# A change to a kernel

A Trainium2 kernel in Tile. Each change is traced through the code before it is run; then its result is given, and at the end why.

## The inputs

From the reference program:

~~~python
D_MODEL = 1024
BATCH = 1
SEQ = 1024
DEPTH = 1
DEC_BATCH = 8
DEC_SEQ = 4
PAST_LEN = 8192
PAGE_SIZE = 128
D_SSM = D_MODEL
SSM_HEAD_DIM = 64
SSM_HEADS = D_SSM // SSM_HEAD_DIM
SSM_GROUPS = 2
SSM_STATE = 128
SSM_CONV = 4
SSM_CHUNK = 128
D_XBC = D_SSM + 2 * SSM_GROUPS * SSM_STATE
D_POOL = D_MODEL
POOL_WINDOWS = (2, 4, 8, 16)
POOL_GROUPS = len(POOL_WINDOWS)
POOL_GROUP_DIM = D_POOL // POOL_GROUPS
POOL_HIST = max(POOL_WINDOWS) - 1
D_MIX = D_SSM + D_POOL
D_IN_PROJ = D_SSM + D_XBC + SSM_HEADS + D_POOL
N_MEM = 256
MEM_HEADS = 4
MEM_HEAD_DIM = D_MODEL // MEM_HEADS
D_FF = 2816
FFN_CONV = 3
EPS = 1e-6
kernel_name = 'ssd_multiscale_pool_hybrid_decoder_step'
~~~

The reference program's inputs, by name, type and shape:

~~~text
x_prompt: float32 [1, 1024, 1024]
x_sample: float32 [8, 4, 1024]
mem_prompt: float32 [1, 256, 1024]
state_ssm: float32 [1, 8, 16, 64, 128]
state_ssm_conv: float32 [1, 8, 3, 1536]
state_pool: float32 [1, 8, 15, 1024]
state_ffn_conv: float32 [1, 8, 2, 5632]
cache_mem_k: float32 [1, 8, 256, 4, 256]
cache_mem_v: float32 [1, 8, 256, 4, 256]
norm_mix: float32 [1, 1024]
w_in: float32 [1, 1024, 3600]
ssm_conv_w: float32 [1, 4, 1536]
ssm_conv_b: float32 [1, 1536]
ssm_dt_bias: float32 [1, 16]
ssm_a_log: float32 [1, 16]
ssm_d: float32 [1, 16]
ssm_norm: float32 [1, 1024]
w_pool: float32 [1, 4, 256, 256]
pool_scale: float32 [1, 1024]
w_out: float32 [1, 2048, 1024]
norm_mem: float32 [1, 1024]
norm_memkv: float32 [1, 1024]
w_mq: float32 [1, 1024, 1024]
w_mk: float32 [1, 1024, 1024]
w_mv: float32 [1, 1024, 1024]
w_mo: float32 [1, 1024, 1024]
norm_ffn: float32 [1, 1024]
w_up: float32 [1, 1024, 5632]
ffn_conv_w: float32 [1, 3, 5632]
ffn_conv_b: float32 [1, 5632]
w_down: float32 [1, 2816, 1024]
final_norm: float32 [1024]
~~~

## The kernel

This version passes the check below. Parts that the changes do not touch are left out, as marked.

~~~python
from collections import deque
from contextlib import ExitStack
import concourse.bass as bass
import concourse.tile as tile
from concourse import mybir
F32 = mybir.dt.float32
F32R = mybir.dt.float32r
AF = mybir.ActivationFunctionType
ALU = mybir.AluOpType
AX = mybir.AxisListType
NOSYNC = mybir.DependencyInfo(mybir.DependencyClass.NoSync, mybir.DependencyReason.SCHED_ONLY)
P = 128
D = 1024
KT = 8
TP = 1024
TS = 32
R3 = 3 * TS
T = TP + TS
TH = T // 2
HB = TH // 2
BW = 352
NB = 3
H = 16
NMEM = 256
DFF = 2816
NJ = DFF // P
EPS = 1e-6
WARM = 6
LOADS = "kxkxxkxkxkxxvxvvvvv"
KV_TICKS = (6, 9, 18, 28, 36, 44, 57, 62, 64, 66, 67, 68, 73, 77)
SQ_TICKS = (14, 23, 28, 37, 44, 50, 54, 59)
XS_TICKS = (70, 72, 74, 77, 80, 83, 86, 89)
SQ_POOL = (1, 3)
KV_LD = (8, 9, 10, 14, 15)
KV_POOL = (5, 11, 13)
XL_POOL = (1, 3, 5, 7)
MN_TICK = 20
MN_STEP = 12
XN_TICK = 63
XN_LAG = 6
VZ = "ppzppzpzpzpzpzzz"
SSD_EVERY = 3
SSD_PACE = 1.6
SAMPLE_EVERY = 2
GATE_EVERY = 1.5
FOLD_EVERY = 1.2
WINDOWS = (2, 4, 8, 16)
AHEAD = 1
UP_AHEAD = 5
CONV_EVERY = 3
NPRE = 4
RL_LAG = 7
XBC_ORDER = (8, 10, 0, 1, 2, 3, 9, 11, 4, 5, 6, 7)
UP_CUTS = ((0, 528), (528, 800), (800, 1104))
LB = ((0, 400), (400, 400))
FOLD_LAG = 1
JGROUPS = [(0, 3), (3, 6), (6, 9), (9, 12), (12, 15), (15, 18), (18, 22)]
PAR_COLS = {}
_n = 0
for _name, _w in (("norm_mix", 8), ("norm_mem", 8), ("norm_memkv", 8), ("norm_ffn", 8), ("final", 8),
                  ("ssm_norm", 8), ("pool_scale", 8), ("ssm_d", 8), ("cw", 48), ("cb", 12),
# ... lines 62 to 64 left out
NPAR = _n
CST_COLS = {"ident": 0, "ones": 128, "U": 256, "Us": 384, "Sb": 480, "bm": 576, "mask": 584, "inv": 840}
NCST = 840 + 64
def body(ctx, tc, A):
    nc = tc.nc
    strict = [False]
    class InOrder:
        def __init__(self, eng):
            self.eng, self.last = eng, None
        def __getattr__(self, name):
            fn = getattr(self.eng, name)
            def call(*args, **kwargs):
                i = fn(*args, **kwargs)
                if strict[0] and self.last is not None:
                    tc.add_manual_dep(i.ins, self.last, NOSYNC, reason="program order")
                if strict[0] != "after":
                    self.last = i.ins.name
                return i
            return call
    V, S, G, PE, DQ = [InOrder(e) for e in (nc.vector, nc.scalar, nc.gpsimd, nc.tensor, nc.sync)]
    gate = [None]
    marks = {}
    def dma(out, in_, after=None):
        d = DQ.dma_start(out, in_)
        after = after or gate[0]
        if after is not None:
            tc.add_manual_dep(d.ins, after.name, NOSYNC, reason="load order")
        return d
    cp = ctx.enter_context(tc.tile_pool(name="cp", bufs=1))
    sp = ctx.enter_context(tc.tile_pool(name="sp", bufs=32))
    tp = ctx.enter_context(tc.tile_pool(name="tp", bufs=4))
    wp = ctx.enter_context(tc.tile_pool(name="wp", bufs=3))
    mp = ctx.enter_context(tc.tile_pool(name="mp", bufs=2))
    early = ExitStack()
    lp = early.enter_context(tc.tile_pool(name="lp", bufs=3))
    pms = ctx.enter_context(tc.tile_pool(name="pms", bufs=2, space=bass.MemoryType.PSUM))
    wide = ExitStack()
    pmm = [None]
    def psum_mode(banks):
        wide.close()
        pmm[0] = wide.enter_context(tc.tile_pool(name="pmm", bufs=6 // banks, space=bass.MemoryType.PSUM))
    cst = cp.tile([P, 256], F32, name="cst")
    par = cp.tile([P, NPAR], F32, name="par")
    ident = cst[:, 0:128]
    ones = cst[:, 128:256]
    def pc(name, i, n=1):
        o = PAR_COLS[name] + i
        return par[:, o:o + n]
    def stile(dt=F32, w=T):
        return sp.tile([P, w], dt, tag="S", name="s")
    def ttile():
        return tp.tile([P, 1191], F32, tag="T", name="t")
    def ldtile():
        return lp.tile([P, T], F32, tag="ld", name="ld")
    def mmtile():
        return pmm[0].tile([P, NB, 512], F32, tag="mm", name="mm")
    def hmtile():
        return pmm[0].tile([P, 2, 512], F32, tag="hm", name="hm")
    def mbtile():
        return pmm[0].tile([P, 512], F32, tag="mb", name="mb")
    def mstile():
        return pms.tile([P, 512], F32, tag="ms", name="ms")
    scr = {
# ... lines 128 to 132 left out
        "x1": tc.dram_tile([8, P, T], F32, name="scr_x1"),
        "acc": tc.dram_tile([8, 2, P, TH], F32, name="scr_acc"),
    }
    steps, sources, issue = [], [], {}
    ready = deque()
    raws = {}
    at = [0]
    late = {}
    def wtile():
        return wp.tile([P, 512], F32, tag="wr", name="wr")
    def stmp():
        return late["ws"].tile([P, 512], F32, tag="ws", name="ws")
    def load(i):
        if i in raws:
            return
        src, alloc = sources[i]
        raw = alloc()
        w = 1
        for d in src.shape[1:]:
            w *= d
        dst = raw[:, :w]
        dma(dst if len(src.shape) == 2 else dst.rearrange("p (k o) -> p k o", k=src.shape[1]), src)
        raws[i] = (raw, w)
    def source(src, step, ahead, alloc=wtile):
        sources.append((src, alloc))
        issue.setdefault(max(0, step - ahead), []).append(len(sources) - 1)
        return len(sources) - 1
    def prep():
        n = at[0]
        at[0] += 1
        steps[n]()
        for i in issue.get(n, ()):
            load(i)
    def wsplit(raw, w):
        hi = wp.tile([P, 512], F32R, tag="wh", name="wh")
        S.activation(hi[:, :w], raw[:, :w], AF.Copy)
        lo = wp.tile([P, 512], F32R, tag="wl", name="wl")
        V.tensor_tensor(lo[:, :w], raw[:, :w], hi[:, :w].bitcast(F32), op=ALU.subtract)
        ready.append((hi, lo, w))
    def plain(i):
        load(i)
        wsplit(*raws[i])
    def plains(srcs):
        for src in srcs:
            i = source(src, len(steps), AHEAD)
            steps.append(lambda i=i: plain(i))
    def up_part(j, n):
        return A["w_up"][2 * j + 2 - int(n[1]), int(n[2]) - 1]
    def paired(j, between):
        q, ids = {}, {}
        def get(n):
            load(ids[n])
            q[n] = raws[ids[n]][0]
        def adds():
            for n in ("a11", "a21", "a22"):
                get(n)
            for n, x, y, op in (("s1", "a21", "a22", ALU.add), ("s2", "s1", "a11", ALU.subtract)):
                q[n] = stmp()
                V.tensor_tensor(q[n], q[x], q[y], op=op)
            V.tensor_tensor(q["a21"], q["a11"], q["a21"], op=ALU.subtract)
        def one(n):
            if n == "s2":
                get("a12")
                q["s4"] = stmp()
                V.tensor_tensor(q["s4"], q["a12"], q["s2"], op=ALU.subtract)
            wsplit(q[n], 512)
        steps.insert(len(steps) - 1, adds)
        n0 = len(steps) - 2
        for n, ahead in (("a11", UP_AHEAD), ("a21", UP_AHEAD - 1), ("a22", UP_AHEAD - 2), ("a12", UP_AHEAD - 3)):
            ids[n] = source(up_part(j, n), n0, ahead, wtile if n == "a11" else stmp)
        for n in ("a11", "s2", "s1", "s4", "a21", "a22", "a12"):
            if j >= NPRE or n not in ("a11", "a12"):
                steps.append(lambda n=n: one(n))
            plains(between[:1])
            between = between[1:]
        plains(between)
    plains(A["w_in"][m, h] for m in range(28) for h in range(2))
    plains(scr["wop"][4 * h:4 * h + 4, :, m * P:(m + 1) * P].rearrange("k p o -> p k o")
           for m in range(8) for h in range(2))
    for nm in ("w_out_y", "w_mq", "w_mo", "w_mo"):
        plains(A[nm][m, h] for m in range(8) for h in range(2))
    plains(up_part(j, n) for j in range(NPRE) for n in ("a11", "a12"))
    ffn_order = []
    for gi, (j0, j1) in enumerate(JGROUPS):
        for j in range(j0, j1):
            mixed = gi > 0 and j == j0 + 1
            ffn_order.append((j, gi - 1 if mixed else None))
            paired(j, [A["w_dn"][gi - 1, m] for m in range(8)] if mixed else [])
    def next_unit():
        while len(ready) < 2 and at[0] < len(steps):
            prep()
        return ready.popleft()
    cur = [None, 0]
    def next_block():
        if cur[0] is None or cur[1] >= cur[0][2]:
            cur[0], cur[1] = next_unit(), 0
        hi, lo, _ = cur[0]
        c = cur[1]
        cur[1] = c + P
        return hi[:, c:c + P], lo[:, c:c + P]
    bgs = []
    hooks = []
    def tick():
        for hk in list(hooks):
            hk[0] -= 1
            if hk[0] <= 0:
                hooks.remove(hk)
                hk[1]()
        if bgs:
            b = bgs[0]
            b[1] += 1
            if b[1] >= b[2]:
                b[1] -= b[2]
                if next(b[0], 0) == 0:
                    bgs.pop(0)
    def later(n, fn):
        hooks.append([n, fn])
    def background(gen, every):
        bgs.append([gen, 0, every])
    def pace(every):
        if bgs:
            bgs[0][2] = every
    def drain():
        while bgs:
            while next(bgs[0][0], 0) != 0:
                pass
            bgs.pop(0)
    def mm_full(nk, xh, xl):
        ps = mmtile()
        for k in range(nk):
            whi, wlo = next_block()
            for pi, (w, x) in enumerate(((whi, xh[k]), (whi, xl[k]), (wlo, xh[k]))):
                for b in range(NB):
                    PE.matmul(ps[:, b, :BW], lhsT=w, rhs=x[:, b * BW:(b + 1) * BW],
                              start=(k == 0 and pi == 0), stop=(k == nk - 1 and pi == 2))
            tick()
        return ps
    def v3(t):
        return t[:, :T].rearrange("p (b n) -> p b n", b=NB)
    def split(src, w=T, scale=None, dst=None):
        hi, lo = dst or (stile(F32R), stile(F32R))
        if scale is None:
            S.activation(hi[:, :w], src, AF.Copy)
            V.tensor_tensor(lo[:, :w], src, hi[:, :w].bitcast(F32), op=ALU.subtract)
        else:
            S.activation(hi[:, :w], src, AF.Identity, scale=scale)
            V.scalar_tensor_tensor(lo[:, :w], src, scale, hi[:, :w].bitcast(F32),
                                   op0=ALU.mult, op1=ALU.subtract)
        return hi, lo
    def sq_add(sq, src, first, w=T, eng=None):
        if first:
            S.activation(sq[:, :w], src, AF.Square)
        else:
            t = ttile()
            S.activation(t[:, :w], src, AF.Square)
            (eng or V).tensor_tensor(sq[:, :w], sq[:, :w], t[:, :w], op=ALU.add)
    def norm_cols(sq, w, n, after=None):
        nt = (w + P - 1) // P
        su = mp.tile([P, 16], F32, tag="nsu", name="nsu")
        if w % P:
            V.memset(su, float(n))
        for c0 in range(0, nt, 4):
            c1 = min(c0 + 4, nt)
            ps = mstile()
            for c in range(c0, c1):
                wc = min(P, w - c * P)
                i_ = PE.transpose(ps[:wc, (c - c0) * P:(c - c0 + 1) * P], sq[:, c * P:c * P + wc], ident)
                if after is not None:
                    tc.add_manual_dep(i_.ins, after.name, NOSYNC, reason="order")
            nf = c1 - c0 - (1 if w < c1 * P else 0)
            if nf:
                V.tensor_reduce(su[:, c0:c0 + nf], ps[:, :nf * P].rearrange("p (c f) -> p c f", c=nf),
                                axis=AX.X, op=ALU.add)
            if c0 + nf < c1:
                wc = w - (c1 - 1) * P
                V.tensor_reduce(su[:wc, c1 - 1:c1], ps[:wc, nf * P:(nf + 1) * P], axis=AX.X, op=ALU.add)
        return norm_rs(su[:, :nt], nt, n)
    def norm_rs(su, nt, n):
        v = mp.tile([P, 16], F32, tag="nv", name="nv")
        V.tensor_scalar(v[:, :nt], su, 1.0 / n, EPS, op0=ALU.mult, op1=ALU.add)
        s = mp.tile([P, 16], F32, tag="ns", name="ns")
        S.activation(s[:, :nt], v[:, :nt], AF.Sqrt)
        r0 = mp.tile([P, 16], F32, tag="nr0", name="nr0")
        V.reciprocal(r0[:, :nt], s[:, :nt])
        t = mp.tile([P, 16], F32, tag="nt", name="nt")
        V.tensor_tensor(t[:, :nt], r0[:, :nt], r0[:, :nt], op=ALU.mult)
        V.scalar_tensor_tensor(t[:, :nt], t[:, :nt], -0.5, v[:, :nt], op0=ALU.mult, op1=ALU.mult)
        r = mp.tile([P, 16], F32, tag="nr", name="nr", bufs=3)
        V.scalar_tensor_tensor(r[:, :nt], t[:, :nt], 1.5, r0[:, :nt], op0=ALU.add, op1=ALU.mult)
        return r
    def bc_cols(r, w, out):
        c = 0
        while c * P < w:
            ps = mstile()
            c0 = c
            wsum = 0
            while c < c0 + 4 and c * P < w:
                wc = min(P, w - c * P)
                PE.transpose(ps[:, wsum:wsum + wc], r[:wc, c:c + 1].to_broadcast([wc, P]), ident[:wc, :wc])
                wsum += wc
                c += 1
            V.tensor_copy(out[:, c0 * P:c0 * P + wsum], ps[:, :wsum])
    def norm_bc(sq, w=T, n=D):
        r = norm_cols(sq, w, n)
        rb = lp.tile([P, T], F32, tag="rbc", name="rbc", bufs=1)
        bc_cols(r, w, rb)
        return rb
    def sq_tile():
        return lp.tile([P, T], F32, tag="sq", name="sq", bufs=1)
    xpool_cm = tc.tile_pool(name="xa", bufs=1)
    xa = xpool_cm.__enter__()
    cst2 = xa.tile([P, NCST - 256], F32, name="cst2")
    def cc(name, w, rows=P):
        o = CST_COLS[name] - 256
        return cst2[:rows, o:o + w]
    umat = cc("U", 128)
    dtp = xa.tile([P, 4, 9, H], F32, name="dtp")
    dt_t, de_t, acs_t, cd_t = [dtp[:, i] for i in range(4)]
    chist = xa.tile([P, 12, 8, 3], F32, name="chist")
    warm = lp.tile([P, T], F32, tag="rbc", name="warm", bufs=1)
# ... lines 353 to 355 left out
    ps = mbtile()
    for _ in range(WARM):
        PE.matmul(ps, lhsT=warm[:, :P], rhs=warm[:, :512], start=True, stop=True)
    strict[0] = True
    mraw = [ttile(), ttile()]
    dma(par, A["par"])
    dma(mraw[0][:, :1024], A["memT"][0])
    kv_w = deque()
    kv_q = deque()
    kv_src = [A["w_mk"][m] for m in range(8)] + [A["w_mv"][i] for i in range(8)]
    kv_n = [0]
    def kv_load():
        if kv_src:
            raw = ldtile() if 16 - len(kv_src) in KV_LD else stile()
            dma(raw[:, :1024], kv_src.pop(0))
            kv_w.append(raw)
    lows = []
    def flush():
        while lows:
            lows.pop(0)()
    def kv_weights():
        raw = kv_w.popleft()
        hi, lo = stile(F32R), stile(F32R)
        S.activation(hi[:, :1024], raw[:, :1024], AF.Copy)
        n = kv_n[0]
        kv_n[0] += 1
        def low():
            (G if n in KV_POOL else V).tensor_tensor(lo[:, :1024], raw[:, :1024], hi[:, :1024].bitcast(F32),
                                                     op=ALU.subtract)
            if n >= 8:
                kv_load()
# ... lines 387 to 389 left out
    def kv_get():
        while not kv_q:
            kv_weights()
        if len(kv_q) == 1:
            flush()
        return kv_q.popleft()
    mh, ml = [], []
    msq = []
    def mem_sq(i):
        t = ttile()
        S.activation(t[:, :1024], mraw[i][:, :1024], AF.Square)
        G.tensor_tensor(t[:, :512], t[:, :512], t[:, 512:1024], op=ALU.add)
        msq.append(t)
    def mem_sum():
        a, b = msq
        G.tensor_tensor(a[:, :512], a[:, :512], b[:, :512], op=ALU.add)
        G.tensor_tensor(rmb, a[:, :256], a[:, 256:512], op=ALU.add)
    def mem_split(i):
        hi, lo = stile(F32R), stile(F32R)
        for k in range(4):
            c = slice(k * 256, (k + 1) * 256)
            g = pc("norm_memkv", 4 * i + k)
            marks["mh"] = S.activation(hi[:, c], mraw[i][:, c], AF.Identity, scale=g).ins
            V.scalar_tensor_tensor(lo[:, c], mraw[i][:, c], g, hi[:, c].bitcast(F32),
                                   op0=ALU.mult, op1=ALU.subtract)
            mh.append(hi[:, c])
            ml.append(lo[:, c])
    xs = []
    def x_load():
        x = stile()
        dma(x[:, :T], A["xT"][len(xs)])
        xs.append(x)
# ... lines 422 to 437 left out
    rmb = xa.tile([P, 256], F32, name="rmb")
    mem_r = []
    xsq = []
    def x_sq(k):
        if k == 0:
            xsq.append(sq_tile())
        sq_add(xsq[0], xs[k][:, :T], k == 0, eng=G if k in SQ_POOL else V)
    hh, hl = [], []
    def x_split(k, rb):
        V.scalar_tensor_tensor(xs[k][:, :T], xs[k][:, :T], pc("norm_mix", k), rb[:, :T],
                               op0=ALU.mult, op1=ALU.mult)
        hi, lo = stile(F32R), stile(F32R)
        S.activation(hi[:, :T], xs[k][:, :T], AF.Copy)
        flush()
        lows.append(lambda: (G if k in XL_POOL else V).tensor_tensor(
            lo[:, :T], xs[k][:, :T], hi[:, :T].bitcast(F32), op=ALU.subtract))
        hh.append(hi)
        hl.append(lo)
    xr = []
    def x_bc():
        xr.append(lp.tile([P, T], F32, tag="rbc", name="rbc", bufs=1))
        bc_cols(xr[1], T, xr[2])
# ... lines 460 to 470 left out
    def k_out(m, ps):
        t = ko[m // 4]
        V.tensor_tensor(t[:, (m % 4) * 256:(m % 4 + 1) * 256], ps, rmb, op=ALU.mult)
        if m % 4 == 3:
            dma(A["o_k"][m - 3:m + 1].rearrange("t p m -> p t m"), t[:, :1024].rearrange("p (t m) -> p t m", t=4))
    for m in range(8):
        ps = mbtile()[:, :256]
        whi, wlo = kv_get()
# ... lines 479 to 515 left out
    wd = tp.tile([P, 1191], F32R, tag="T", name="wd")[:, :256].rearrange("p (k s h) -> p k s h", k=KT, s=2)
# ... lines 517 to 519 left out
    ps = mmtile()
    for k in range(KT):
        for pi, x in enumerate((hh[k], hl[k])):
# ... lines 523 to 529 left out
        ps = mstile()
# ... lines 531 to 537 left out
        ws = [w[:, i * 144:(i + 1) * 144] for i in range(8)]
        x, u, s, s2, pl, da, ea = ws[:7]
        def v9(a):
            return a.rearrange("p (c h) -> p c h", c=9)
# ... lines 542 to 550 left out
        V.tensor_scalar(s, u, 2.0, None, op0=ALU.add)
        V.reciprocal(s, s)
        V.tensor_tensor(s, s, u, op=ALU.mult)
        V.tensor_tensor(s2, s, s, op=ALU.mult)
# ... lines 555 to 557 left out
        V.scalar_tensor_tensor(pl, pl, 1.0, s, op0=ALU.add, op1=ALU.mult)
        V.tensor_scalar(x, x, 0.0, None, op0=ALU.max)
        dtf = dt_t.rearrange("p c h -> p (c h)")
        V.scalar_tensor_tensor(dtf, pl, 2.0, x, op0=ALU.mult, op1=ALU.add)
# ... lines 562 to 579 left out
        V.tensor_tensor(de_t, de_t, dt_t, op=ALU.mult)
        at = ttile()
# ... lines 582 to 593 left out
    def xbc_tile(f):
        ps = mm_full(KT, hh, hl)
        raw = ttile()
# ... lines 597 to 602 left out
        st = mp.tile([P, 27], F32, tag="cst27", name="cst27")
# ... lines 604 to 660 left out
    def ssd_group(c, g):
        l = slice(c * P, (c + 1) * P)
        Bf, Cf = xb[8 + g], xb[10 + g]
        ps = mstile()
        PE.transpose(ps[:, 0:P], Bf[:, l], ident)
        PE.matmul(ps[:, P:2 * P], lhsT=Bf[:, l], rhs=Cf[:, l], start=True, stop=True)
        btm = xa.tile([P, P], F32, tag="btm", name="btm", bufs=2)
        S.activation(btm, ps[:, 0:P], AF.Copy)
        cbm = xa.tile([P, P], F32, tag="cbm", name="cbm", bufs=2)
        V.tensor_tensor(cbm, ps[:, P:2 * P], umat, op=ALU.mult)
        grp[g] = (btm, cbm)
    def ssd_load(c, g, hf):
        h0 = 8 * g + 4 * hf
        at = stile()
        dma(at[:, 0:512].rearrange("p (h l) -> p h l", h=4),
            scr["acs"][h0:h0 + 4, c * P:(c + 1) * P].partition_broadcast(P))
        return at
    def ssd_pre(c, g, hf, at):
# ... lines 679 to 684 left out
        ps = mstile()
        for i in range(2):
            PE.transpose(ps[:, i * P:(i + 1) * P], xb[h0 // 2 + i][:, l], ident)
        xd = xa.tile([P, 2, 4, 64], F32, tag="xd", name="xd", bufs=2)
# ... lines 689 to 699 left out
        S.activation(am, am, AF.Exp, scale=-1.0 if hf else 1.0)
        V.tensor_tensor(am, am, cbm.unsqueeze(1).to_broadcast([P, 4, P]), op=ALU.mult)
# ... lines 702 to 705 left out
        py = mstile()
# ... lines 707 to 731 left out
    def ssd_sample():
# ... lines 733 to 737 left out
        def rep3(i):
            return xr[:, i * R3:(i + 1) * R3]
        yield
        yield
        ps = mstile()
# ... lines 743 to 765 left out
        xst = tp.tile([P, 1191], F32R, tag="T", name="xst")
# ... lines 767 to 773 left out
        cdx = xa.tile([P, 16, 8], F32, name="cdx")
# ... lines 775 to 781 left out
        V.tensor_scalar(msc, msc, 0.0, None, op0=ALU.min)
# ... lines 783 to 786 left out
        e4 = xa.tile([P, 4], F32, name="e4")
# ... lines 788 to 862 left out
        ps = mm_full(KT, hh, hl)
        raw = ttile()
# ... lines 865 to 872 left out
        gi = f // 2
# ... lines 874 to 876 left out
        lo = 0
# ... lines 878 to 893 left out
    def z_tile(f):
        ps = mm_full(KT, hh, hl)
        t = ttile()
        S.activation(v3(t), ps[:, :, :BW], AF.Silu)
        dma(scr["z"][f], t[:, :T])
# ... lines 899 to 908 left out
        hi, lo = split(t[:, :T])
# ... lines 910 to 912 left out
    def gate_group(g):
# ... lines 914 to 925 left out
        rb = lp.tile([P, T], F32, tag="rbc", name="rbc", bufs=1)
# ... lines 927 to 933 left out
    def gate_all():
        yield from gate_group(0)
        yield from gate_group(1)
    background(gate_all(), GATE_EVERY)
    for m in range(8):
        ps = mm_full(KT, p2h, p2l)
# ... lines 940 to 948 left out
        ps = mm_full(KT, yh, yl)
# ... lines 950 to 954 left out
        hi, lo = split(t[:, :T], scale=pc("norm_mem", m))
# ... lines 956 to 959 left out
    xb_cm = tc.tile_pool(name="xat", bufs=1)
    xt = xb_cm.__enter__()
    qs = xt.tile([P, 8, TS], F32, name="qs")
    qh, ql = [], []
    for m in range(8):
        ps = mm_full(KT, hh, hl)
# ... lines 966 to 968 left out
        hi, lo = split(t[:, :T])
# ... lines 970 to 973 left out
    def sample_attn():
        maskt = xt.tile([P, 256], F32, name="maskt")
# ... lines 976 to 984 left out
        ps = mstile()
# ... lines 986 to 1027 left out
        os_ = xt.tile([P, 256], F32, name="os_")
# ... lines 1029 to 1033 left out
        for h in range(4):
            for dt2 in range(2):
                hi, lo = oh[2 * h + dt2], ol[2 * h + dt2]
                src = pt[:, dt2 * P + 32 * h:dt2 * P + 32 * h + 32]
                S.activation(hi[:, TP:T], src, AF.Copy)
                V.tensor_tensor(lo[:, TP:T], src, hi[:, TP:T].bitcast(F32), op=ALU.subtract)
        yield
    def softmax_rows(sc, n):
        mx = mp.tile([P, 2], F32, tag="mx", name="mx", bufs=3)
        V.tensor_reduce(mx[:, :n], sc, axis=AX.X, op=ALU.max)
        V.tensor_scalar(mx[:, :n], mx[:, :n], -1.0 / 16, None, op0=ALU.mult)
        p = xt.tile([P, 2, 256], F32, tag="p", name="p", bufs=4)
        sm = mp.tile([P, 2], F32, tag="smx", name="smx", bufs=3)
        for i in range(n):
            S.activation(p[:, i], sc[:, i], AF.Exp, scale=1.0 / 16, bias=mx[:, i:i + 1], accum_out=sm[:, i:i + 1])
        V.reciprocal(sm[:, :n], sm[:, :n])
        for i in range(n):
            V.tensor_scalar(p[:, i], p[:, i], sm[:, i:i + 1], None, op0=ALU.mult)
        return p
    kvs = {}
    def load_kv(h):
        kv = ldtile()
        dma(kv[:, 0:512].rearrange("p (t m) -> p t m", t=2), A["o_k"][2 * h:2 * h + 2].rearrange("t p m -> p t m"))
        dma(kv[:, 512:1024].rearrange("p (t m) -> p t m", t=2),
            A["o_v"][:, :, h * 256:(h + 1) * 256].rearrange("t p m -> p t m"))
        kvs[h] = split(kv[:, :1024], w=1024)
    def attn_scores(h, lb):
# ... lines 1061 to 1065 left out
        for q in range(2):
            ps = mbtile()
            for i in range(2):
                lt = slice(lb * 512 + (2 * q + i) * P, lb * 512 + (2 * q + i + 1) * P)
                n = 0
                for dt2 in range(2):
                    kc = slice(dt2 * 256, dt2 * 256 + 256)
                    for a, b_ in ((qh, kvh), (qh, kvl), (ql, kvh)):
                        PE.matmul(ps[:, i * 256:(i + 1) * 256], lhsT=a[2 * h + dt2][:, lt], rhs=b_[:, kc],
# ... lines 1075 to 1078 left out
    def attn_tr(h, lb, pts):
        pth, ptl = stile(F32R), stile(F32R)
        for mt in range(2):
            ps = mbtile()
            for q in range(2):
                for i in range(2):
                    o = (2 * q + i) * P
                    PE.transpose(ps[:, o:o + P], pts[q][:, i, mt * P:(mt + 1) * P], ident)
            c = slice(mt * 512, (mt + 1) * 512)
            S.activation(pth[:, c], ps, AF.Copy)
            V.tensor_tensor(ptl[:, c], ps, pth[:, c].bitcast(F32), op=ALU.subtract)
        return pth, ptl
    def attn_out(h, lb, pth, ptl):
        kvh, kvl = kvs[h]
        for dt2 in range(2):
            ps = mbtile()
            n = 0
            for mt in range(2):
                vc = slice(512 + mt * 256 + dt2 * P, 512 + mt * 256 + (dt2 + 1) * P)
                c = slice(mt * 512, (mt + 1) * 512)
                for a, b_ in ((kvh, pth), (kvh, ptl), (kvl, pth)):
                    PE.matmul(ps, lhsT=a[:, vc], rhs=b_[:, c], start=(n == 0), stop=(n == 5))
                    n += 1
            oc = slice(lb * 512, (lb + 1) * 512)
            hi, lo = oh[2 * h + dt2], ol[2 * h + dt2]
            S.activation(hi[:, oc], ps, AF.Copy)
            V.tensor_tensor(lo[:, oc], ps, hi[:, oc].bitcast(F32), op=ALU.subtract)
    psum_mode(1)
    background(sample_attn(), 1)
    aun = [(h, lb) for h in range(4) for lb in range(2)]
    load_kv(0)
    st = attn_scores(0, 0)
    tick()
    for u, (h, lb) in enumerate(aun):
        if lb == 0 and h < 3:
            load_kv(h + 1)
        if u + 1 < len(aun):
            st2 = attn_scores(*aun[u + 1])
        pt_ = attn_tr(h, lb, st)
        tick()
        attn_out(h, lb, *pt_)
        st = st2
    drain()
    psum_mode(3)
    xb_cm.__exit__(None, None, None)
    early.close()
    sx = ctx.enter_context(tc.tile_pool(name="sx", bufs=4))
    late["ws"] = ctx.enter_context(tc.tile_pool(name="ws", bufs=6))
    qp = ctx.enter_context(tc.tile_pool(name="qp", bufs=3))
    lh, rh = slice(0, TH), slice(TH, T)
    psum_mode(2)
    sq = stile()
    xs = [stile() for _ in range(8)]
    hs = [None] * 8
    rb = stile()
    def v2(t):
        return t.rearrange("p (b n) -> p b n", b=2)
    def parts(hi, lo, raw):
        S.activation(hi, raw, AF.Copy)
        V.tensor_tensor(lo, raw, hi.bitcast(F32), op=ALU.subtract)
    def scaled(m, c):
        V.scalar_tensor_tensor(xs[m][:, c], xs[m][:, c], pc("norm_ffn", m), rb[:, c], op0=ALU.mult, op1=ALU.mult)
    def norm_half(c):
        r = norm_cols(sq[:, c], TH, D)
        yield
        bc_cols(r, TH, rb[:, c])
        yield
    def inputs_rh():
        yield
        yield from norm_half(rh)
        for m in range(8):
            scaled(m, rh)
            hs[m] = sx.tile([P, T], F32R, tag="S", name="s") if m < 4 else stile(F32R)
            parts(hs[m][:, rh], hs[m][:, lh], xs[m][:, rh])
            yield
            yield
    for c in (rh, lh):
        for m in range(8):
            t = ttile()
            dma(t[:, :TH], scr["x1"][m][:, c])
            ps = hmtile()
            for k in range(KT):
                if k % 4 == 0:
                    whi, wlo, _ = next_unit()
                wc = slice((k % 4) * P, (k % 4 + 1) * P)
                for pi, (w, x) in enumerate(((whi, oh[k]), (whi, ol[k]), (wlo, oh[k]))):
                    for b in range(2):
                        o = c.start + b * HB
                        PE.matmul(ps[:, b, :HB], lhsT=w[:, wc], rhs=x[:, o:o + HB],
                                  start=(k == 0 and pi == 0), stop=(k == KT - 1 and pi == 2))
                tick()
            V.tensor_tensor(v2(xs[m][:, c]), ps[:, :, :HB], v2(t[:, :TH]), op=ALU.add)
            dma(scr["acc"][m, c.start // TH], xs[m][:, c])
            u = sq if m == 0 else ttile()
            o = c if m == 0 else slice(0, TH)
            S.activation(u[:, o], xs[m][:, c], AF.Square)
            if m:
                G.tensor_tensor(sq[:, c], sq[:, c], u[:, o], op=ALU.add)
        if c is rh:
            background(inputs_rh(), 2)
    drain()
    act = {}
    xop = {"b11": [(t[:, rh], t[:, lh]) for t in hs[:4]], "b21": [(t[:, rh], t[:, lh]) for t in hs[4:]]}
    def inputs_lh():
        yield
        yield
        g = norm_half(lh)
        yield next(g)
        for _ in range(RL_LAG):
            yield
        yield next(g)
        ts = []
        for k in range(4):
            a, b, t = xs[k], xs[4 + k], ttile()
            scaled(k, lh)
            scaled(4 + k, lh)
            V.tensor_tensor(t[:, lh], a[:, lh], a[:, rh], op=ALU.subtract)
            V.tensor_tensor(t[:, rh], b[:, lh], t[:, lh], op=ALU.subtract)
            yield
            hi, lo = stile(F32R), stile(F32R)
            parts(hi[:, rh], lo[:, rh], t[:, rh])
            xop["t2"].append((hi[:, rh], lo[:, rh]))
            ts.append((hi[:, lh], lo[:, lh], t[:, lh]))
            G.tensor_tensor(b[:, rh], b[:, rh], t[:, rh], op=ALU.subtract)
            G.tensor_tensor(a[:, lh], b[:, lh], a[:, lh], op=ALU.subtract)
            yield
        for k in range(4):
            parts(*ts[k])
            xop["t1"].append(ts[k][:2])
            yield
        ts = []
        for k in range(4):
            hi, lo = stile(F32R), stile(F32R)
            ts.append((hi[:, rh], lo[:, rh], xs[k][:, lh]))
            parts(hi[:, lh], lo[:, lh], xs[4 + k][:, lh])
            xop["b22"].append((hi[:, lh], lo[:, lh]))
            yield
        for k in range(4):
            parts(*ts[k])
            xop["t3"].append(ts[k][:2])
            yield
        for k in range(4):
            if k % 2 == 0:
                hi, lo = stile(F32R), stile(F32R)
            c = (lh, rh)[k % 2]
            parts(hi[:, c], lo[:, c], xs[4 + k][:, rh])
            xop["t4"].append((hi[:, c], lo[:, c]))
            yield
    for n in ("t1", "t2", "b22", "t3", "t4"):
        xop[n] = []
    inputs = inputs_lh()
    background(inputs, 1)
    def o8(t):
        return t[:, TP:T].rearrange("p (b t) -> p b t", b=8)
    def product(name):
        while len(xop[name]) < 4:
            next(inputs)
        ps = hmtile()
        whi, wlo, _ = next_unit()
        for k, (xh, xl) in enumerate(xop[name]):
            wc = slice(k * P, (k + 1) * P)
            for pi, (w, x) in enumerate(((whi, xh), (wlo, xh), (whi, xl))):
                for b in range(2):
                    PE.matmul(ps[:, b, :HB], lhsT=w[:, wc], rhs=x[:, b * HB:(b + 1) * HB],
                              start=(k == 0 and pi == 0), stop=(k == 3 and pi == 2))
            tick()
        return ps[:, :, :HB]
    def plus(out, ps, in_):
        V.tensor_tensor(v2(out), ps, v2(in_), op=ALU.add)
    e0, e1 = slice(2, 2 + TH), slice(2 + TH, 2 + T)
    pre = {}
    def first(j):
        q = stile() if j < NPRE else qp.tile([P, TH], F32, tag="q", name="q")
        S.activation(v2(q[:, lh]), product("b11"), AF.Copy)
        pre[j] = q
    def second(j):
        q = pre[j]
        plus(q[:, rh], product("b21"), q[:, lh])
    def up(j, mid):
        fh = mp.tile([P, 2, 8, 2], F32, tag="fh", name="fh", bufs=3)
        dma(fh, A["ffn_hist"][j])
        st = mp.tile([P, 2, 18], F32, tag="fst", name="fst", bufs=2)
        cuts = UP_CUTS if j == NJ - 1 else ((0, 1104),)
        raws2, cv = [None, None], {}
        out = []
        def ends(s):
            raw = raws2[s]
            ext = raw[:, 1058:1106].rearrange("p (b t) -> p b t", b=8)
            G.memset(raw[:, 0:2], 0.0)
            G.tensor_copy(ext[:, :, 0:2], fh[:, s])
            S.activation(ext[:, :, 2:6], raw[:, 1026:1058].rearrange("p (b t) -> p b t", b=8), AF.Copy)
            G.tensor_copy(st[:, s, 0:2], raw[:, 1024:1026])
            G.tensor_copy(st[:, s, 2:18].rearrange("p (b t) -> p b t", b=8), ext[:, :, 4:6])
        def conv(s, a, b):
            raw = raws2[s]
            if s not in cv:
                cv[s] = ttile()
            c = cv[s]
            f = 2 * j + s
            S.activation(c[:, a:b], raw[:, a + 2:b + 2], AF.Identity, scale=pc("fw", 3 * f + 2), bias=pc("fb", f))
            for q in range(2):
                V.scalar_tensor_tensor(c[:, a:b], raw[:, a + q:b + q], pc("fw", 3 * f + q), c[:, a:b],
                                       op0=ALU.mult, op1=ALU.add)
            if s == 0:
                S.activation(c[:, a:b], c[:, a:b], AF.Silu)
        def gated(a, b):
            if a == 0:
                out.extend((stile(F32R), stile(F32R)))
            hi, lo = out
            g = cv[0]
            V.tensor_tensor(g[:, a:b], g[:, a:b], cv[1][:, a:b], op=ALU.mult)
            e = min(b, TP)
            S.activation(hi[:, a:e], g[:, a:e], AF.Copy)
            V.tensor_tensor(lo[:, a:e], g[:, a:e], hi[:, a:e].bitcast(F32), op=ALU.subtract)
            if b > TP:
                gs = g[:, 1058:1106].rearrange("p (b t) -> p b t", b=8)[:, :, 0:4]
                S.activation(o8(hi), gs, AF.Copy)
                V.tensor_tensor(o8(lo), gs, o8(hi).bitcast(F32), op=ALU.subtract)
        if j not in pre:
            first(j)
            mid()
        q = pre[j][:, lh]
        p = product("t2")
        r0 = ttile()
        plus(r0[:, e1], p, q)
        mid()
        plus(r0[:, e0], product("t1"), r0[:, e1])
        mid()
        p = product("b22")
        r1 = ttile()
        if j < NPRE:
            S.activation(r1[:, e1], pre[j][:, rh], AF.Copy)
        raws2[0], raws2[1] = r0, r1
        plus(r1[:, e0], p, r0[:, e0])
        mid()
        p = product("t3")
        plus(r0[:, e0], p, r0[:, e0])
        plus(r0[:, e1], p, r0[:, e1])
        last = len(cuts) > 1
        if last:
            for s in range(2):
                G.memset(raws2[s][:, 0:2], 0.0)
                conv(s, *cuts[0])
            gated(*cuts[0])
        mid()
        p = product("t4")
        plus(r0[:, e1], p, r0[:, e1])
        ends(0)
        if last:
            for c in cuts[1:]:
                conv(0, *c)
        mid()
        if j >= NPRE:
            plus(r1[:, e1], product("b21"), q)
        ends(1)
        del pre[j]
        act[j] = out
        dma(A["o_ffn"][j], st)
        if last:
            for c in cuts[1:]:
                conv(1, *c)
                gated(*c)
        else:
            background(rest(conv, gated), CONV_EVERY)
        mid()
    def rest(conv, gated):
        for s in range(2):
            conv(s, 0, 1104)
            yield
        gated(0, 1104)
        yield
    def down(gi, m):
        j0, j1 = JGROUPS[gi]
        whi, wlo, _ = next_unit()
        for hf in range(2):
            t = qp.tile([P, TH], F32, tag="q", name="q")
            dma(t, scr["acc"][m, hf])
            ps = hmtile()
            for k in range(j1 - j0):
                ah, al = act[j0 + k]
                wc = slice(k * P, (k + 1) * P)
                for pi, (w, x) in enumerate(((whi, ah), (whi, al), (wlo, ah))):
                    for b in range(2):
                        o = hf * TH + b * HB
                        PE.matmul(ps[:, b, :HB], lhsT=w[:, wc], rhs=x[:, o:o + HB],
                                  start=(k == 0 and pi == 0), stop=(k == j1 - j0 - 1 and pi == 2))
                tick()
            V.tensor_tensor(v2(t), ps[:, :, :HB], v2(t), op=ALU.add)
            dma(scr["acc"][m, hf], t)
    for j in range(NPRE):
        first(j)
        second(j)
    for j, gi in ffn_order:
        todo = deque(range(8) if gi is not None else ())
        def mid():
            if todo:
                down(gi, todo.popleft())
        up(j, mid)
        while todo:
            mid()
    drain()
    j0 = JGROUPS[-1][0]
    lw = []
    def load_last(m):
        raw = wtile()
        dma(raw, A["w_dn_last"][m])
        t = sx.tile([P, T], F32R, tag="S", name="s") if m < 4 else stile(F32R)
        S.activation(t[:, :512], raw, AF.Copy)
        V.tensor_tensor(t[:, 512:1024], raw, t[:, :512].bitcast(F32), op=ALU.subtract)
        lw.append(t)
    def last_mm(o, m, k, c):
        ah, al = act[j0 + k]
        whi, wlo = lw[m][:, k * P:(k + 1) * P], lw[m][:, 512 + k * P:512 + (k + 1) * P]
        PE.matmul(o, lhsT=whi, rhs=ah[:, c], start=(k == 0), stop=False)
        PE.matmul(o, lhsT=whi, rhs=al[:, c], start=False, stop=False)
        PE.matmul(o, lhsT=wlo, rhs=ah[:, c], start=False, stop=(k == 3))
    sq = stile()
    acc = []
    def load_acc(m):
        t = stile()
        dma(t[:, :T].rearrange("p (h n) -> p h n", h=2), scr["acc"][m].rearrange("h p n -> p h n"))
        acc.append(t)
    def finish(c0, w):
        c = slice(c0, c0 + w)
        r = norm_cols(sq[:, c], w, D)
        yield
# ... lines 1405 to 1413 left out
    def add_out(m, o, c, w):
        V.tensor_tensor(acc[m][:, c], o, acc[m][:, c], op=ALU.add)
        if m == 0:
            S.activation(sq[:, c], acc[m][:, c], AF.Square)
        else:
            t = stile()
            S.activation(t[:, :w], acc[m][:, c], AF.Square)
            V.tensor_tensor(sq[:, c], sq[:, c], t[:, :w], op=ALU.add)
# ... lines 1422 to 1424 left out
    (c0, w), (c1, w1) = LB
    c = slice(c0, c0 + w)
    outs = []
    for _ in range(3):
        ps = hmtile()
        outs += [ps[:, i, :w] for i in range(2)]
    for ks in ((0, 1, 2), (3,)):
# ... lines 1432 to 1441 left out
    psum_mode(1)
    c = slice(c1, c1 + w1)
    fz = None
    for m in range(8):
# ... lines 1446 to 1451 left out
        if fz:
            next(fz, 0)
    c0 = LB[-1][0] + LB[-1][1]
    su = mstile()
    yt = [mbtile() for _ in range(4)]
    fin = []
    def fold(m):
        s_, f = fin[m]
        for i in range(2):
            PE.matmul(su[:, i:i + 1], lhsT=s_[:, i * P:(i + 1) * P], rhs=ones[:, 0:1], start=(m == 0 and i == 0),
                      stop=(m == 7 and i == 1))
        for i in range(2):
            PE.transpose(yt[2 * i + m // 4][:, (m % 4) * P:(m % 4 + 1) * P], f[:, i * P:(i + 1) * P], ident)
    c = slice(c0, T)
    for m in range(8):
        o = mbtile()[:, :256]
# ... lines 1468 to 1470 left out
        V.tensor_tensor(a, o, a, op=ALU.add)
# ... lines 1472 to 1477 left out
        if m >= 1:
            next(fz, 0)
        if m >= FOLD_LAG:
            fold(m - FOLD_LAG)
    for m in range(8 - FOLD_LAG, 8):
        fold(m)
    for _ in fz:
        pass
    r = norm_rs(su[:, :2], 2, D)
    for i in range(2):
        t = stile()
        for hf in range(2):
            d = slice(hf * 512, hf * 512 + 512)
            if hf == 0:
                S.activation(t[:, d], yt[2 * i + hf], AF.Identity, scale=r[:, i:i + 1])
            else:
                V.tensor_scalar(t[:, d], yt[2 * i + hf], r[:, i:i + 1], None, op0=ALU.mult)
            dma(A["o_yt"][i, :, d], t[:, d])
    wide.close()
_OUTS = {
# ... lines 1498 to 1503 left out
    "o_pool_s": (8, P, 8, 15),
    "o_ffn": (NJ, P, 2, 18),
    "o_k": (8, P, NMEM),
    "o_v": (2, P, D),
}
def _layout(inp):
    import numpy as np
    f = np.float32
    def ca(a):
        return np.ascontiguousarray(a)
    def wt(w):
        k, m = w.shape
        a = w.reshape(2, k // 256, P, m // P, P)
        return ca(a.transpose(3, 0, 2, 1, 4).reshape(m // P, 2, P, k // 2))
# ... lines 1518 to 1543 left out
    def cols(v, n):
        return v.reshape(n, P).T
    def rows(v):
        return np.broadcast_to(v[None, :], (P, v.shape[0]))
# ... lines 1548 to 1569 left out
    same = (j[:, None] // 4) == (j[None, :] // 4)
    c[:TS, 384:480] = np.tile(same & (j[:, None] <= j[None, :]), (1, 3))
    c[:TS, 480:576] = np.tile(same, (1, 3))
    c[:R3, 576:584] = (np.tile(j, 3)[:, None] // 4) == np.arange(8)[None, :]
# ... lines 1574 to 1578 left out
def kernel(**inputs):
# ... lines 1580 to 1584 left out
    A = {}
    for name, a in arrays.items():
        A[name] = nc.dram_tensor(name, a.shape, mybir.dt.from_np(a.dtype), kind="ExternalInput").ap()
    for name, shape in _OUTS.items():
        A[name] = nc.dram_tensor(name, shape, F32, kind="ExternalOutput").ap()
# ... lines 1590 to 1593 left out
    conv = np.asarray(r["o_conv"]).reshape(12 * P, 27)
# ... lines 1595 to 1611 left out
~~~

## The check

Each version is built for the chip and then run in the instruction-level simulator with its race detector on. The run must end, and the outputs must be finite and agree with the reference within bounds. A version can fail by a data race, a semaphore race, a deadlock, NaN or inf, wrong values, a read of memory that it has not written, or a refusal by the build. The simulator fills memory that was never written with NaN and refuses most reads of bytes that still belong to an earlier tile. Tile gives a tile its slot at its first write; tiles of one tag take their slots in the order in which the code first writes them, while other ready work may be reordered; a deadlock over slots is found when the kernel is built.

## Change 1, to the kernel above

~~~diff
--- before.py
+++ after.py
@@ -45,11 +45,14 @@
 GATE_EVERY = 1.5
 FOLD_EVERY = 1.2
 WINDOWS = (2, 4, 8, 16)
-AHEAD = 1
+AHEAD = 2
 UP_AHEAD = 5
-CONV_EVERY = 3
-NPRE = 4
-RL_LAG = 7
+CONV_EVERY = 4
+DOWN_AT = ("0000000", "1111111", "1000000")
+NPLAIN = 2
+RL_LAG = 5
+X_EVERY = 1.6
+X_ON_V = False
 XBC_ORDER = (8, 10, 0, 1, 2, 3, 9, 11, 4, 5, 6, 7)
 UP_CUTS = ((0, 528), (528, 800), (800, 1104))
 LB = ((0, 400), (400, 400))
@@ -201,23 +204,25 @@
         for n, ahead in (("a11", UP_AHEAD), ("a21", UP_AHEAD - 1), ("a22", UP_AHEAD - 2), ("a12", UP_AHEAD - 3)):
             ids[n] = source(up_part(j, n), n0, ahead, wtile if n == "a11" else stmp)
         for n in ("a11", "s2", "s1", "s4", "a21", "a22", "a12"):
-            if j >= NPRE or n not in ("a11", "a12"):
-                steps.append(lambda n=n: one(n))
-            plains(between[:1])
-            between = between[1:]
-        plains(between)
+            steps.append(lambda n=n: one(n))
+            plains(between.pop(0))
     plains(A["w_in"][m, h] for m in range(28) for h in range(2))
     plains(scr["wop"][4 * h:4 * h + 4, :, m * P:(m + 1) * P].rearrange("k p o -> p k o")
            for m in range(8) for h in range(2))
     for nm in ("w_out_y", "w_mq", "w_mo", "w_mo"):
         plains(A[nm][m, h] for m in range(8) for h in range(2))
-    plains(up_part(j, n) for j in range(NPRE) for n in ("a11", "a12"))
+    for _ in range(2):
+        plains(A["w_up"][2 * j + r, h] for j in range(NPLAIN) for r in range(2) for h in range(2))
     ffn_order = []
     for gi, (j0, j1) in enumerate(JGROUPS):
         for j in range(j0, j1):
-            mixed = gi > 0 and j == j0 + 1
-            ffn_order.append((j, gi - 1 if mixed else None))
-            paired(j, [A["w_dn"][gi - 1, m] for m in range(8)] if mixed else [])
+            mids, m = [], sum(int(c) for s in DOWN_AT[:j - j0] for c in s)
+            for c in DOWN_AT[j - j0] if gi > 0 and j - j0 < len(DOWN_AT) else "0" * 7:
+                mids.append([(gi - 1, m + i) for i in range(int(c))])
+                m += int(c)
+            ffn_order.append((j, mids))
+            if j >= NPLAIN:
+                paired(j, [[A["w_dn"][g, m] for g, m in x] for x in mids])
     def next_unit():
         while len(ready) < 2 and at[0] < len(steps):
             prep()
@@ -1179,6 +1184,8 @@
     drain()
     act = {}
     xop = {"b11": [(t[:, rh], t[:, lh]) for t in hs[:4]], "b21": [(t[:, rh], t[:, lh]) for t in hs[4:]]}
+    XP = V if X_ON_V else G
+    bt = []
     def inputs_lh():
         yield
         yield
@@ -1187,11 +1194,22 @@
         for _ in range(RL_LAG):
             yield
         yield next(g)
+        for n, i in (("b12", 0), ("b22", 4)):
+            for k in range(4):
+                scaled(i + k, lh)
+                if i == 0:
+                    t = stile(F32R)
+                    hi, lo = t[:, lh], t[:, rh]
+                else:
+                    t = (stile(F32R), stile(F32R))
+                    hi, lo = t[0][:, lh], t[1][:, lh]
+                    bt.append((t[0][:, rh], t[1][:, rh], xs[k][:, lh]))
+                parts(hi, lo, xs[i + k][:, lh])
+                xop[n].append((hi, lo))
+                yield
         ts = []
         for k in range(4):
             a, b, t = xs[k], xs[4 + k], ttile()
-            scaled(k, lh)
-            scaled(4 + k, lh)
             V.tensor_tensor(t[:, lh], a[:, lh], a[:, rh], op=ALU.subtract)
             V.tensor_tensor(t[:, rh], b[:, lh], t[:, lh], op=ALU.subtract)
             yield
@@ -1199,23 +1217,17 @@
             parts(hi[:, rh], lo[:, rh], t[:, rh])
             xop["t2"].append((hi[:, rh], lo[:, rh]))
             ts.append((hi[:, lh], lo[:, lh], t[:, lh]))
-            G.tensor_tensor(b[:, rh], b[:, rh], t[:, rh], op=ALU.subtract)
-            G.tensor_tensor(a[:, lh], b[:, lh], a[:, lh], op=ALU.subtract)
+            yield
+            XP.tensor_tensor(b[:, rh], b[:, rh], t[:, rh], op=ALU.subtract)
+            XP.tensor_tensor(a[:, lh], b[:, lh], a[:, lh], op=ALU.subtract)
             yield
         for k in range(4):
             parts(*ts[k])
             xop["t1"].append(ts[k][:2])
             yield
-        ts = []
         for k in range(4):
-            hi, lo = stile(F32R), stile(F32R)
-            ts.append((hi[:, rh], lo[:, rh], xs[k][:, lh]))
-            parts(hi[:, lh], lo[:, lh], xs[4 + k][:, lh])
-            xop["b22"].append((hi[:, lh], lo[:, lh]))
-            yield
-        for k in range(4):
-            parts(*ts[k])
-            xop["t3"].append(ts[k][:2])
+            parts(*bt[k])
+            xop["t3"].append(bt[k][:2])
             yield
         for k in range(4):
             if k % 2 == 0:
@@ -1224,10 +1236,10 @@
             parts(hi[:, c], lo[:, c], xs[4 + k][:, rh])
             xop["t4"].append((hi[:, c], lo[:, c]))
             yield
-    for n in ("t1", "t2", "b22", "t3", "t4"):
+    for n in ("b12", "b22", "t1", "t2", "t3", "t4"):
         xop[n] = []
     inputs = inputs_lh()
-    background(inputs, 1)
+    background(inputs, X_EVERY)
     def o8(t):
         return t[:, TP:T].rearrange("p (b t) -> p b t", b=8)
     def product(name):
@@ -1247,13 +1259,24 @@
         V.tensor_tensor(v2(out), ps, v2(in_), op=ALU.add)
     e0, e1 = slice(2, 2 + TH), slice(2 + TH, 2 + T)
     pre = {}
-    def first(j):
-        q = stile() if j < NPRE else qp.tile([P, TH], F32, tag="q", name="q")
-        S.activation(v2(q[:, lh]), product("b11"), AF.Copy)
-        pre[j] = q
-    def second(j):
-        q = pre[j]
-        plus(q[:, rh], product("b21"), q[:, lh])
+    def plain_product(r, names):
+        while any(len(xop[n]) < 4 for n in names):
+            next(inputs)
+        ps = hmtile()
+        for h, name in enumerate(names):
+            whi, wlo, _ = next_unit()
+            for k, (xh, xl) in enumerate(xop[name]):
+                wc = slice(k * P, (k + 1) * P)
+                for pi, (w, x) in enumerate(((whi, xh), (wlo, xh), (whi, xl))):
+                    for b in range(2):
+                        PE.matmul(ps[:, b, :HB], lhsT=w[:, wc], rhs=x[:, b * HB:(b + 1) * HB],
+                                  start=(h == 0 and k == 0 and pi == 0), stop=(h == 1 and k == 3 and pi == 2))
+                tick()
+        return ps[:, :, :HB]
+    def up_rh(j):
+        pre[j] = stile()
+        for r in range(2):
+            S.activation(v2(pre[j][:, (lh, rh)[r]]), plain_product(r, ("b11", "b21")), AF.Copy)
     def up(j, mid):
         fh = mp.tile([P, 2, 8, 2], F32, tag="fh", name="fh", bufs=3)
         dma(fh, A["ffn_hist"][j])
@@ -1294,10 +1317,20 @@
                 gs = g[:, 1058:1106].rearrange("p (b t) -> p b t", b=8)[:, :, 0:4]
                 S.activation(o8(hi), gs, AF.Copy)
                 V.tensor_tensor(o8(lo), gs, o8(hi).bitcast(F32), op=ALU.subtract)
-        if j not in pre:
-            first(j)
-            mid()
-        q = pre[j][:, lh]
+        if j < NPLAIN:
+            for r in range(2):
+                p = plain_product(r, ("b12", "b22"))
+                raws2[r] = ttile()
+                S.activation(raws2[r][:, e1], pre[j][:, (lh, rh)[r]], AF.Copy)
+                S.activation(v2(raws2[r][:, e0]), p, AF.Copy)
+                ends(r)
+            act[j] = out
+            dma(A["o_ffn"][j], st)
+            background(rest(conv, gated), CONV_EVERY)
+            return
+        q = qp.tile([P, TH], F32, tag="q", name="q")
+        S.activation(v2(q), product("b11"), AF.Copy)
+        mid()
         p = product("t2")
         r0 = ttile()
         plus(r0[:, e1], p, q)
@@ -1306,8 +1339,6 @@
         mid()
         p = product("b22")
         r1 = ttile()
-        if j < NPRE:
-            S.activation(r1[:, e1], pre[j][:, rh], AF.Copy)
         raws2[0], raws2[1] = r0, r1
         plus(r1[:, e0], p, r0[:, e0])
         mid()
@@ -1328,10 +1359,8 @@
             for c in cuts[1:]:
                 conv(0, *c)
         mid()
-        if j >= NPRE:
-            plus(r1[:, e1], product("b21"), q)
+        plus(r1[:, e1], product("b21"), q)
         ends(1)
-        del pre[j]
         act[j] = out
         dma(A["o_ffn"][j], st)
         if last:
@@ -1345,8 +1374,12 @@
         for s in range(2):
             conv(s, 0, 1104)
             yield
+        while live[0] > 3:
+            yield
+        live[0] += 1
         gated(0, 1104)
         yield
+    live = [0]
     def down(gi, m):
         j0, j1 = JGROUPS[gi]
         whi, wlo, _ = next_unit()
@@ -1365,17 +1398,16 @@
                 tick()
             V.tensor_tensor(v2(t), ps[:, :, :HB], v2(t), op=ALU.add)
             dma(scr["acc"][m, hf], t)
-    for j in range(NPRE):
-        first(j)
-        second(j)
-    for j, gi in ffn_order:
-        todo = deque(range(8) if gi is not None else ())
+        if m == 7:
+            live[0] -= j1 - j0
+    for j in range(NPLAIN):
+        up_rh(j)
+    for j, mids in ffn_order:
+        mids = deque(mids)
         def mid():
-            if todo:
-                down(gi, todo.popleft())
+            for gm in mids.popleft():
+                down(*gm)
         up(j, mid)
-        while todo:
-            mid()
     drain()
     j0 = JGROUPS[-1][0]
     lw = []
~~~

### Trace

1. The diff, hunk by hunk.
- Constants: `AHEAD` 1 to 2 (tag wr), `CONV_EVERY` 4, `RL_LAG` 5, `X_EVERY` 1.6, new `DOWN_AT` and `NPLAIN`; `NPRE` is removed.
- `paired`: always seven `one(n)` steps, with `between.pop(0)` after each.
- Weight list: the a11/a12 units for `NPRE` become `w_up[2*j+r, h]` for j=0,1, twice. `ffn_order` carries a list of seven mids.
- `inputs_lh`: b12/b22 operands are made first (4 plus 8 S tiles). The `ts` loop gains a yield and its products run on `XP` = G. t3 uses `bt`.
- `background(inputs, X_EVERY)`.
- `plain_product` and `up_rh` replace `first` and `second`; `pre[j]` is an S tile.
- `up`: a plain branch for j<2 with T tiles `raws2[r]`; otherwise a `qp` tile.
- `rest`: waits on `live`. `down`: lowers `live` at m==7. The main loop uses lists of mids.

2. `AHEAD`. Tag wr has 3 slots. After step n the load for n+2 is issued, so the tiles of n, n+1 and n+2 are wanted, and step n's reads are already in the code. Three fit. Near `paired`, a11 is written at step n0-5 and read until n0+2, while plains pass through the other two slots; their readers are earlier steps. The `scr["wop"]` loads also move one step earlier. Whether their writers precede them depends on left-out lines of `fold_pool`, so this is not decided here.

3. Unit order. `up_rh(0)` uses r=0 with h=0,1, then r=1 with h=0,1; then j=1. That is the order `j, r, h` of the first pass of `plains`. The second pass serves `up(0)` and `up(1)` alike. For j>=2 the step order a11, s2, s1, s4, a21, a22, a12 meets the products b11, t2, t1, b22, t3, t4, b21, with seven `mid()` calls against seven list entries. `DOWN_AT` sums to 0+7+1 = 8. This agrees.

4. Does the `live` wait spin for ever in `drain()`? Gated calls raise it by one each. j=4's `rest` would stop, but `down(0, 7)` runs in the first mid of `up(5)`, at tick 10 of that call (4 for b11, 6 for down), and `rest(4)` tests at its tick 20 with `live` 1. The same pattern repeats to j=20, and j=21 gates directly. No endless loop arises.

5. Which `next(inputs)` call traces what? Yields before the b12 loop: 2, one from `next(g)`, 5 for `RL_LAG`, one from the second `next(g)`; 9 in all. The b12/b22 loop gives 8, so calls 10 to 17. The `ts` loop has 3 yields per k: the two V subtractions that first write `t` are in calls 18, 21, 24 and 27, and `parts` for t2 are in calls 19, 22, 25 and 28. The first t1 `parts(*ts[0])` is in call 30.

6. At which ticks? `bgs` is empty after `drain()`, so `inputs` is at its head with period 1.6. Each `plain_product` ticks 8 times. `up_rh(0)` and `up_rh(1)` take 32 ticks, hence 20 calls. `up(0)` r=0 takes ticks 33 to 40, hence 25 calls in total; its names b12 and b22 were full at call 17, so no direct `next` is made. r=1 takes ticks 41 to 48: call 27 falls at tick 44 and call 28 at tick 45.

7. Do the T slots suffice? `tp` has `bufs=4` for tag T. First writes in code order:
- call 18: t0
- call 21: t1
- call 24: t2
- after tick 40: `raws2[0] = ttile()`, written by `S.activation(raws2[r][:, e1], ...)`
- call 27, tick 44: t3, by `V.tensor_tensor(t[:, lh], ...)`

t3 is the fifth tile. Who could free a slot before it? `ts.append((hi[:, lh], lo[:, lh], t[:, lh]))` keeps t0 until `parts(*ts[0])` in call 30. t1 and t2 are kept until later calls still. `raws2[0]` is read by `conv` in `rest(0)`, which is queued only at the end of `up(0)` and behind `inputs` in `bgs`.

8. Could the later readers run ahead of t3's write? `V` and `S` are `InOrder`, and `strict[0] = True` puts a program-order edge between successive instructions of each engine. The `lo` half of `parts(*ts[0])` is a V subtraction three calls after t3's V write. It cannot pass it, and `conv`'s V instructions come after it too. So t3's V write waits for a slot that only a later V instruction frees: a cycle. The printed lines contain no switch of `strict[0]` near here; some lines elsewhere are left out.

9. Are the S slots enough as a second check? Tag S has 32. Live after call 17, with sq and rb finished: xs 8, hs[4..7] 4 (hs[0..3] are in `sx`), pre 2, b12 4, b22/t3 pairs 8; total 26. The t2/t1 pairs add 2 per k: 32 after k=2, 34 with k=3 at call 28. xs stays live for t3 and t4, hs for b11/b21, b12 for `up(1)`. The earliest release is `pre[0]`, whose last reader is the r=1 `S.activation` of `up(0)`, traced after tick 48 and so after the k=3 `S.activation` on the same ordered queue. A second cycle. While `inputs` ran, the old code peaked at 12+3+8+8 = 31, and stood lower once t3's parts had released xs[0..3], t4's tiles included: it stays within 32, which fits the count.

10. Does the old flow show why T once sufficed? There `up` started with `product("t2")`, whose `while len(xop[name]) < 4` guard needs all four `t` tiles traced first, and r0 is requested only after it. The first r0 write then waits for t1 parts, which `product("t1")` or ticks bring; `plus(r0[:, e1], ...)` still has to come after enough of them. With period 1 and 32 ticks in `second`/`first`, the generator was already past call 30 by then. In the new plain branch nothing waits for t1.

11. Remaining places. `qp` q tiles: 3 slots, used by q and the downs, and q is last read at b21's `plus`. With "1111111", twelve of the fourteen down tiles pass through the other two slots while q is held, each freed by its own store. `XP` = G touches SBUF only, which is legal. PSUM `hmtile` has three slots of two banks and each product is evacuated at once.

12. Weighing. The T cycle at call 27 is met first and holds on every schedule, since V is kept in program order and tiles of one tag take slots in code order; the S cycle follows one call later. The `wop` load stays open but lies in unseen lines. The forecast is that the build finds a slot deadlock.

Verdict before the run: it deadlocks (chance of passing: 4 in 100).

### Result

The version deadlocked.

~~~text
DeadlockException: Deadlock detected!
Tile t_10437 (needed by I-10438, InstActivation from kernel.py::80) is waiting for a slot of tag 'T' of pool 'tp' (bufs=4); all of that tag's slots are held by t_10100, t_10188, t_10271, t_10353.
Tile fh_11532 (needed by I-11533, InstDMACopy from kernel.py::80) is waiting for a slot of tag 'fh' (without tag= or offset=, a tile's tag is its name) of pool 'mp' (bufs=3); all of that tag's slots are held by fh_10362, fh_10636, fh_10904.
Tile wr_10913 (needed by I-10914, InstDMACopy from kernel.py::80) is waiting for a slot of tag 'wr' (without tag= or offset=, a tile's tag is its name) of pool 'wp' (bufs=3); all of that tag's slots are held by wr_10373, wr_10647, wr_10836.
Tile hm_10520 (needed by I-10525, InstMatmult from kernel.py::80) is waiting for a slot of tag 'hm' (without tag= or offset=, a tile's tag is its name) of pool 'pmm' (bufs=3); all of that tag's slots are held by hm_10406, hm_10444, hm_10480.
Tile wh_10597 (needed by I-10598, InstActivation from kernel.py::80) is waiting for a slot of tag 'wh' (without tag= or offset=, a tile's tag is its name) of pool 'wp' (bufs=3); all of that tag's slots are held by wh_10481, wh_10521, wh_10557.
Tile ws_10686 (needed by I-10687, InstDMACopy from kernel.py::80) is waiting for a slot of tag 'ws' (without tag= or offset=, a tile's tag is its name) of pool 'ws' (bufs=6); all of that tag's slots are held by ws_10411, ws_10449, ws_10485, ws_10552, ws_10554, ws_10641.
If the tiles on a line above must be live at the same time, raise bufs= for their tag or give some of them another tag.
  line 1622, in kernel: with tile.TileContext(nc) as tc, ExitStack() as ctx:
~~~

## Trying a fix

Tag `T` is held by t_10100, t_10188, t_10271 and t_10353: by the code's order they are `raws2[0]` and `raws2[1]` of `up(0)` and `up(1)`. The plain branch appends `rest` behind `inputs` in `bgs`. `inputs` needs 42 calls at 1.6 ticks, so it ends at tick 68; `rest(0)` first acts at tick 72, when `S.activation` in `conv` writes t_10437, a fifth tile. Only `conv` frees `raws2`: a cycle. Steps 7 and 8 stopped at t3 instead, but the run passed it, so V likely is not held in program order here. The plain branch sets it off; the `fh`, `wr`, `hm`, `wh` and `ws` waits follow. A repair must request both `cv` tiles before the next `up` requests `raws2`. Queueing `rest` in front of `inputs` does this and keeps four slots.

~~~diff
--- before.py
+++ after.py
@@ -1327,5 +1327,5 @@
             act[j] = out
             dma(A["o_ffn"][j], st)
-            background(rest(conv, gated), CONV_EVERY)
+            bgs.insert(0, [rest(conv, gated), 0, CONV_EVERY])
             return
         q = qp.tile([P, TH], F32, tag="q", name="q")
~~~

`rest(0)` requests its `cv` tiles at ticks 4 and 8 of `up(1)`, before `raws2[0]`; `rest(1)` does so before `r0` of `up(2)`. Four T slots then turn over. `inputs` pauses at call 30, and the guards of `product` bring the rest. Tag S is the main risk: at the t4 tiles it needs at most 4+8+8+4+4+4 = 32, provided t3's parts release `xs[0..3]` early. The earlier `wop` loads remain unseen. Success is likelier than not. Chance of passing: 77 in 100.

The patched version passed the check.

The patched version passes, which confirms that the queue order was the fault and that `AHEAD = 2` holds. The patch cures it; it was not run on a chip. It gives up advancing `inputs` on ticks while `rest(0)` and `rest(1)` run. The forecast's "bring the rest" is false: ticks advance `inputs` again after `rest(1)`. That V is not held in order there follows from `t3` having had its slot; the lines that would switch `strict[0]` are left out. The try's "must request both" is too strict: more `T` slots would also do if SBUF had room for them, and so would `cv[0]` before the next `raws2[0]` and `cv[1]` before the next `raws2[1]`. The pause comes after call 29, not 30, because repeated subtraction of 1.6 in floating point puts call 30 at tick 49. No other place needs mending.

## Why change 1 failed

`tick()` advances only `bgs[0]`, while the main code claims tiles at its own rate. Tiles of one tag take slots in code order, so a queued reader must request its own output tile before its producers fill the tag. That rule decides the case.

In the kernel before the change, `first` and `second` made 32 ticks at period 1. `inputs` ended at its 36th call, inside `up(0)`'s t2 product, so `rest(0)` headed the list as soon as it was queued.

On a chip. The build stops while the instructions are being ordered, so no program exists and nothing reaches a chip.

The trace in hindsight. The outcome was right but the cause was wrong. Step 7 held the key fact, `rest(0)` "behind `inputs` in `bgs`", but did not follow it to `up(1)`.

- Step 6, "hence 20 calls" and "hence 25 calls in total": each is one too many. At tick 8 the counter is 1.5999999999999996, so call 5 comes at tick 9, and calls 20 and 25 come at ticks 33 and 41. Calls 27 and 28 fall where the step puts them.
- Step 8, "a cycle": the waiting tile's first write is an InstActivation, while t3's is a `V.tensor_tensor`. By the code's order t3 is neither a waiter nor a holder. Whether `strict[0]` still ordered V there rested on left-out lines, which likely switch it.
- Step 9, "A second cycle": the message lists no waiting `S` tile, and the patched version passes with the same `S` tiles.
- Step 12, "The T cycle at call 27 is met first": the wait is at tick 72, in `up(2)`.

Step 2's `wop` doubt is settled for the check: the patched version keeps `AHEAD = 2` and passes.

To carry over. When a change lets a producer finish several iterations before a single background list reaches the queued consumer, count the tiles held until the queued consumer's first step, and include the tile that step itself needs.
